# A change to a kernel

A Trainium2 kernel in raw Bass. Each change is traced through the code before it is run; then its result is given, and at the end why.

## The inputs

From the reference program:

~~~python
D_MODEL = 1024
BATCH = 1
SEQ = 256
DEPTH = 2
D_MIX = D_MODEL
SSD_INNER = D_MODEL // 2
SSD_HEAD_DIM = 64
SSD_HEADS = SSD_INNER // SSD_HEAD_DIM
SSD_GROUPS = 2
SSD_HEADS_PER_GROUP = SSD_HEADS // SSD_GROUPS
SSD_STATE = 64
SSD_CONV = 4
SSD_CHUNK = 128
SSD_CONV_DIM = SSD_INNER + 2 * SSD_GROUPS * SSD_STATE
DT_MIN = 0.001
DT_MAX = 0.1
MLA_HEADS = 4
MLA_Q_RANK = D_MODEL // 4
MLA_KV_RANK = D_MODEL // 8
MLA_NOPE = 64
MLA_ROPE = 32
MLA_V = 64
MLA_OUT = MLA_HEADS * MLA_V
MLA_SCALE = (MLA_NOPE + MLA_ROPE) ** -0.5
MLA_Q_BLOCK = 128
ROPE_THETA = 10000.0
GM_GROUPS = 4
GM_GROUP_DIM = 64
GM_WIDTH = GM_GROUPS * GM_GROUP_DIM
GM_CHUNK = 128
IN_SIZES = (SSD_INNER, SSD_INNER, SSD_GROUPS * SSD_STATE, SSD_GROUPS * SSD_STATE, SSD_HEADS,
            MLA_Q_RANK, MLA_KV_RANK, MLA_ROPE, GM_WIDTH, GM_WIDTH)
D_IN = sum(IN_SIZES)
D_FF = 2816
N_EXPERTS = 8
TOP_K = 2
DN_ALPHA = (2 * DEPTH) ** 0.25
DN_BETA = (8 * DEPTH) ** -0.25
LN_EPS = 1e-5
RMS_EPS = 1e-6
def setup_inputs(seed=0):
    out = dict(first_inputs(seed))
    for name, value in second_inputs(seed + 1).items():
        if name != "x":
            out[name + "_2"] = value
    return out
def setup_inputs(seed=0):
    import zlib
    import numpy as np
    out = dict(_drawn_inputs(seed))
    spreads = {}
    factors = {'ssd_conv_b': 3.813,
     'ssd_d': 4.956,
     'ssd_norm_w': 4.964,
     'mla_q_norm': 8.0,
     'mla_kv_norm': 8.0,
     'gm_ln_g': 8.0,
     'gm_ln_b': 8.0,
     'b_mod_2': 3.017,
     'norm_mix_2': 8.0,
     'moba_q_norm_2': 8.0,
     'moba_k_norm_2': 8.0,
     'moba_out_norm_2': 8.0,
     'diff_q_norm_2': 8.0,
     'diff_k_norm_2': 8.0,
     'diff_lambda_2': 4.617,
     'diff_subln_2': 8.0,
     'norm_ffn_2': 7.094}
    for name, (base, spread) in spreads.items():
        noise = np.random.default_rng([zlib.crc32(name.encode()), seed]).standard_normal(out[name].shape)
        drawn = base * np.exp(spread * noise) if base else spread * noise
        out[name] = __import__('jax').numpy.asarray(drawn.astype(out[name].dtype))
    for name, factor in factors.items():
        out[name] = (out[name] * factor).astype(out[name].dtype)
    return out
~~~

## The kernel

This version passes the check below. Parts that the changes do not touch are left out, as marked.

~~~python
from contextlib import ExitStack, nullcontext
import concourse.bass as bass
from concourse import mybir
F32 = mybir.dt.float32
I32 = mybir.dt.int32
F32R = mybir.dt.float32r
KEEP, WIDE = mybir.dt.bfloat16, 256
ALU = mybir.AluOpType
ACT = mybir.ActivationFunctionType
AXX = mybir.AxisListType.X
ALPHA = (2 * 2) ** 0.25
LAM_INIT = [0.2, 0.35550906759096926]
# ... lines 13 to 54 left out
        before, self.held[b] = self.held[b], key
# ... lines 56 to 59 left out
def hybrid_kernel(nc, a, out):
    ctx = ExitStack()
    with ctx:
# ... lines 63 to 85 left out
        XN, xl = sb_over("XN", [128, 2, 1024], "xl")
# ... lines 87 to 102 left out
        both = sb("both", [128, 16])
# ... lines 104 to 138 left out
        bank = [ctx.enter_context(nc.psum_tensor(f"bank{i}", [128, 512], F32)) for i in range(8)]
# ... lines 140 to 159 left out
        XNf = XN[:, :, :].rearrange("p t c -> p (t c)")
# ... lines 161 to 348 left out
        main, many, few = Signals("main"), Signals("many"), Signals("few")
# ... lines 350 to 355 left out
        signals = [*main.all(), *many.all(), *few.all(), s_acc, s_pool, *s_drain, *s_ring, s_c2, s_cst, s_x, s_pa, s_pb, s_pd,
# ... lines 357 to 390 left out
        def tensor_program(pe):
# ... lines 392 to 410 left out
            def busy(n, *free, ps=None):
                ps = ps or Y[0][0]
                for z in free:
                    pe.wait_ge(*at(*z))
                for _ in range(n):
                    pe.matmul(ps[:, :], ones.bitcast(KEEP)[:, 0:128], cst[:, 0:WIDE].bitcast(KEEP), start=True, stop=True)
            def gemv(key):
# ... lines 418 to 422 left out
                for k in range(2):
                    col = 2 * p + k + (0 if m < 4 else 8)
                    for i in range(8):
                        x = pe.matmul(ps[:, 64 * i:64 * i + 64], w[:, k, 128 * i:128 * i + 128], bc(csil[:, col:col + 1], [128, 64]), start=p == 0 and k == 0 and i == 0, stop=False)
                        if i % 4 == 3:
                            busy(1, ps=Y[1][1])
                x.then_inc(*main.prod(("mod used", m, j, p)))
            def first_gate(p):
                key = "mod", 0, 2, p
                w = ring[where[key] % NS][:, :].rearrange("p (k c) -> p k c", k=2)
                if p == 0:
                    pe.wait_ge(*at("pB"))
                    for h in range(2):
                        psum2("gatesum", 0, h)
                pe.wait_ge(*at("arrived", where[key]))
                for k in range(2):
                    for h in range(2):
                        x = pe.matmul(R2.of("gatesum", 0, h)[:, :], bc(csil[:, 2 * p + k:2 * p + k + 1], [128, 128]), w[:, k, 512 * h:512 * h + 512],
                                      start=p == 0 and k == 0, stop=False)
                x.then_inc(*main.prod(("mod used", 0, 2, p)))
                if p == 3:
                    pe.wait_ge(*at("bias", 0, 2))
                    for h in range(2):
                        x = pe.matmul(R2.of("gatesum", 0, h)[:, :], ones, acc_of(2)[:, 512 * h:512 * h + 512], start=False, stop=True)
                        x.then_inc(*main.small(("gatesum", 0, h), ("sum", 0, 2)))
            def first_sum(j):
                ps, v = Y[0][j], acc_of(j)
                pe.wait_ge(*at("acc", 0, j))
                for i in range(8):
                    x = pe.matmul(ps[:, 64 * i:64 * i + 64], v[:, 128 * i:128 * i + 128], ones[:, 0:64], start=False, stop=i == 7)
                x.then_inc(*main.small(("sum", 0, j)))
            def together(m):
                ps = psum("together", m)
                for j in range(2):
                    pe.wait_ge(*at("acc", m, j))
                    for i in range(8):
                        x = pe.matmul(ps[:, 8 * j + i:8 * j + i + 128], sums_at(m, j)[0][:, 128 * i:128 * i + 128], ones, start=True, stop=True)
                x.then_inc(*main.small(("sum", m, 0), ("sum", m, 1)))
            def summed(place):
                for m, j in sums.get(place, []):
                    if (m, j) == (0, 2):
                        continue
                    v = sums_at(m, j)[0]
                    if j < 2:
                        ps = psum("sum", m, j)
                        pe.wait_ge(*at("acc", m, j))
                        for i in range(8):
                            x = pe.matmul(ps[:, i:i + 128], v[:, 128 * i:128 * i + 128], ones, start=True, stop=True)
                        x.then_inc(*main.small(("sum", m, j)))
                    else:
                        pe.wait_ge(*at("acc", m, j))
                        for h in range(2):
                            ps = psum("gatesum", m, h)
                            x = pe.matmul(ps[:, :], ones, v[:, 512 * h:512 * h + 512], start=True, stop=True)
                            x.then_inc(*main.small(("gatesum", m, h), ("sum", m, j)))
            def to_features(key, src, ready, steps=range(4), second_half=None, take=psum, fill=0, between=(), s=main):
                ban = {}
                if fill:
                    ban[steps[0]] = take(*key, steps[0])
                    busy(fill, ps=ban[steps[0]])
                for t in range(2):
                    for z in between if t else ():
                        busy(8, z)
                    for name in ready[t]:
                        pe.wait_ge(*at(*name))
                    for kk in steps:
                        if t and kk == 2 and second_half:
                            pe.wait_ge(*at(*second_half))
                        if kk not in ban:
                            ban[kk] = take(*key, kk)
                        for i in range(2):
                            kc = 2 * kk + i
                            x = pe.transpose(ban[kk][:, 256 * i + 128 * t:256 * i + 128 * t + 128], src[:, t, 128 * kc:128 * kc + 128], ident)
                        if t:
                            x.then_inc(*s.turn((*key, "turned", kk)))
            def out_block(name, l, i, y_free, first, tiles):
                if 0 in tiles:
                    summed(turn_of[name, l, i])
                    pe.wait_ge(*at("y", name, l, i))
                for z in y_free:
                    pe.wait_ge(*at(*z))
                for t in tiles:
                    x = out_products(name, l, i, t, first, False)
                if 1 in tiles:
                    x.then_inc(*main.prod(("use", "main", (name, l, i))))
            def out_products(name, l, i, t, first, last, steps=range(2)):
                wh, wl = weights(main, name, l, i)
                for k in steps:
                    kc, z = 2 * i + k, slice(128 * t, 128 * t + 128)
                    for h in range(2):
                        c = slice(1024 * k + 512 * h, 1024 * k + 512 * h + 512)
                        x = product(Y[t][h][:, :], hh[:, kc, z], yl[:, kc, z], wh[:, c], wl[:, c], first and k == 0, last and k == 1)
                return x
            def last_blocks(name, l, *blocks):
                for i in blocks:
                    summed(turn_of[name, l, i])
                for t in range(2):
                    for h, i in ([(h, i) for i in blocks for h in range(2)] if t == 0 else [(h, i) for h in range(2) for i in blocks]):
                        if t == 0 and h == 0:
                            pe.wait_ge(*at("y", name, l, i))
                        wh, wl = weights(main, name, l, i)
                        for k in range(2):
                            kc, z, c = 2 * i + k, slice(128 * t, 128 * t + 128), slice(1024 * k + 512 * h, 1024 * k + 512 * h + 512)
                            x = product(Y[t][h][:, :], hh[:, kc, z], yl[:, kc, z], wh[:, c], wl[:, c], False, i == blocks[-1] and k == 1)
                        if i == blocks[-1]:
                            x.then_inc(*main.prod(("Y", name, l, t, h), *([("use", "main", (name, l, i))] if t and h else [])))
                        elif t and h:
                            x.then_inc(*main.prod(("use", "main", (name, l, i))))
            def swiglu(s, keys, m, y_free):
                groups, unready = [(key, g) for key in keys for g in range(6)], [0, 1, 2, 3]
                for G, (key, g) in enumerate(groups):
                    for n in ("w1", "w3"):
                        up(s, key, g, n, m, unready)
                    if G:
                        before, b = groups[G - 1]
                        last = G == len(groups) - 1
                        for i in results_of(b)[:1 if last else 2]:
                            down(s, before, i, range(2), y_free[before])
                last_down(s, key)
            def up(s, key, g, n, m, unready):
                if n == "w1" and key[0] != "moe" and (*key, n, g, 0) not in FIRST:
# ... lines 544 to 647 left out
            def mixer1(l, m):
# ... lines 649 to 843 left out
                to_features((*M, "yT"), YK, late, range(2, 4), fill=6)
                whole_block(2, [(*M, "mla")] + [("free", *key) for key in R2.held if key], True)
                R2.start()
                to_features((*M, "yT"), YK, [[(*M, "ssd")]] * 2, range(2))
                whole_block(3, [], False)
                last_blocks("wout", l, 0, 1)
            def mixer2(l, m):
# ... lines 851 to 920 left out
                if l == 0:
                    busy(12)
# ... lines 923 to 935 left out
                to_features((*M, "yT"), YK, [[(*M, "diff")]] * 2, range(2, 4), take=psum2)
# ... lines 937 to 949 left out
                to_features((*M, "yT"), YK, [[(*M, "moba", 0)]] * 2, (0,))
# ... lines 951 to 955 left out
                to_features((*M, "yT"), YK, [[(*M, "moba", 1)]] * 2, (1,))
# ... lines 957 to 963 left out
            def rows_turned(t, half):
# ... lines 965 to 967 left out
                for k in range(4):
                    x = pe.transpose(ps[:, 128 * k:128 * k + 128], XN[:, t, 512 * half + 128 * k:512 * half + 128 * k + 128], ident)
# ... lines 970 to 977 left out
            def router():
# ... lines 979 to 988 left out
                busy(5, ("r", 2, 0, 0))
# ... lines 990 to 996 left out
            def gather_first(q):
# ... lines 998 to 1002 left out
                for k in range(2):
                    kc = 2 * q + k
                    for t in range(2):
                        x = pe.matmul(ps[:, 128 * k:128 * k + 128], XN[:, t, 128 * kc:128 * kc + 128], ga_F[:, 0, t, 1, :], start=t == 0, stop=t == 1)
                x.then_inc(*main.small(("few", "gathered", 0, q)))
            def moe_all():
                to_features(("h", 3), XN, [[], []], s=many)
                y_free = {("moe", e): [("r", 2, t, h) if e == 0 else ("many", e - 1, "kept", t, h) for t in range(2) for h in range(2)] for e in range(8)}
                swiglu(many, [("moe", e) for e in range(8)], 3, y_free)
            def moe_picked():
# ... lines 1013 to 1069 left out
                def scatter(e, t):
                    for h in range(2):
                        ps, z = psum("scatter", e, t, h), slice(512 * h, 512 * h + 512)
                        if t == 0:
                            pe.wait_ge(*at("few", "GT", e))
                            pe.wait_ge(*at("few", "y", e, h))
                        if e == 7:
                            x = pe.matmul(ps[:, :], GT[:, 1, 128 * t:128 * t + 128].bitcast(F32), yg[:, z], start=True, stop=True)
                            x.then_inc(*s.small(("few", "scattered", e, t, h)))
                            continue
                        pe.matmul(ps[:, :], GT[:, e % 2, 128 * t:128 * t + 128], yh[:, z], start=True, stop=False)
                        x = pe.matmul(ps[:, :], GT[:, e % 2, 128 * t:128 * t + 128], ylo[:, z], start=False, stop=True)
                        x.then_inc(*s.small(("few", "scattered", e, t, h)))
                for G in range(49):
                    e, g = divmod(G, 6)
                    if e < 8:
# ... lines 1086 to 1089 left out
                        if g in (1, 2) and e:
                            scatter(e - 1, g - 1)
# ... lines 1092 to 1098 left out
                scatter(7, 0)
                scatter(7, 1)
                busy(4)
# ... lines 1102 to 1106 left out
            busy(11, ps=Y[1][1])
            gemv(ON_PE[0])
            pe.wait_ge(*at("pD rows"))
            x = pe.transpose(Y[1][0][:, 0:80], prmD[0:80, :], ident[0:80, 0:80])
            x.then_inc(*main.turn(("pD turned",)))
            to_features(("h", 0), XN, [[("xn", 0, 0)], [("xn", 0, 1)]])
            busy(24, ps=Y[1][1])
            gemv(ON_PE[1])
            first_sum(0)
            busy(28, ps=Y[1][1])
            first_sum(1)
            pe.wait_ge(*at("pA rows"))
            pe.wait_ge(*at("pB rows"))
            pe.wait_ge(*at("pD"))
            pe.transpose(Y[1][0][:, 128:210], prmA[0:82, :], ident[0:82, 0:82])
            x = pe.transpose(Y[1][0][:, 256:292], prmB[0:36, :], ident[0:36, 0:36])
            x.then_inc(*main.turn(("pA turned",), ("pB turned",)))
            busy(3, ps=Y[1][1])
            mixer1(0, 0)
            summed((0, "end"))
            together(1)
            to_features(("h", 1), XN, [[("xn", 1, 0)], [("xn", 1, 1, 0)]], second_half=("xn", 1, 1, 1))
            busy(2, ("r", 0, 0, 0))
            swiglu(main, [("ffn", 0)], 1, {("ffn", 0): [("r", 0, t, h) for t in range(2) for h in range(2)]})
            summed((1, "end"))
            together(2)
            to_features(("h", 2), XN, [[("xn", 2, 0)], [("xn", 2, 1, 0)]], second_half=("xn", 2, 1, 1))
            busy(2, ("r", 1, 0, 0))
            mixer1(1, 2)
            summed((2, "end"))
            router()
            busy(3)
            for q in range(4):
                gather_first(q)
            pe.wait_ge(*at("flag"))
            n = pe.value_load(flag[0:1, 0:1], min_val=0, max_val=256)
            state = R.i, list(R.held)
            with pe.If(n < 129):
                moe_picked()
                for z in (few.prod, few.turn, few.small):
                    pe.wait_ge(*z.last())
            R.i, R.held = state[0], list(state[1])
            with pe.Else():
                moe_all()
                for z in (many.prod, many.turn, many.small):
                    pe.wait_ge(*z.last())
                for t in range(2):
                    for h in range(2):
                        pe.wait_ge(*at("many", 7, "kept", t, h))
            pe.drain().then_inc(*s_drain[0](("drained", 0)))
            R.held = [None] * 4
            for e in range(2):
                pe.wait_ge(*at("drained", e))
            for l in range(2):
                m = 4 + 2 * l
                if l:
                    together(m)
                else:
                    summed((m, "start"))
                    busy(6)
                    busy(4, ("x", 4, 0, 1))
                to_features(("h", m), XN, [[("n", m, 0)], [("n", m, 1, 0)]], second_half=("n", m, 1, 1), between=() if l else (("ln", 4, 1, "var"), ("x", 4, 1, 0)))
                busy(2, *([("r", 5, 0, 0)] if l else []))
                mixer2(l, m)
                summed((m, "end"))
                together(m + 1)
                to_features(("h", m + 1), XN, [[("n", m + 1, 0)], [("n", m + 1, 1, 0)]], second_half=("n", m + 1, 1, 1))
                busy(2, ("r", m, 0, 0))
                swiglu(main, [("ffn2", l)], m + 1, {("ffn2", l): [("r", m, t, h) for t in range(2) for h in range(2)]})
                summed((m + 1, "end"))
        def mla_heads(l):
            M = ("m1", l)
            return [dict(qk=[(qTm[:, h, :], kTm[:, h, :])], v=lambda t, h=h: Vtok[:, t, h, :], out=lambda t, h=h: ov1[:, t, h, :],
                         w=[(*M, nm, hp) for nm in ("qT", "kT") for hp in range(2)] if h == 0 else [], wv=[]) for h in range(4)]
        def qk(gi, h):
            return QK[64 * (h % 2):64 * (h % 2) + 64, gi, h // 2, :]
        def moba_heads(l):
            M = ("m2", l)
            return [dict(qk=[(qk(0, h), qk(1, h))], v=lambda t, h=h: VT[:, t, 64 * h:64 * h + 64], n=64, dst=YK[:, :, 64 * h:64 * h + 64],
                         w=[(*M, "group", g, h // 4) for g in range(2)] if h % 4 == 0 else [],
                         wv=[(*M, "v", h // 4)] if h % 4 == 0 else []) for h in range(8)]
        def diff_heads(l):
            M = ("m2", l)
            return [dict(qk=[(qk(2, 2 * h), qk(3, 2 * h)), (qk(2, 2 * h + 1), qk(3, 2 * h + 1))],
                         v=lambda t, h=h: VT[:, t, 512 + 128 * h:640 + 128 * h], n=128, dst=YK[:, :, 512 + 128 * h:640 + 128 * h],
                         w=[(*M, "group", g, h // 2) for g in (2, 3)] if h % 2 == 0 else [],
                         wv=[(*M, "v", 2 + h // 2)] if h % 2 == 0 else [], lam=lam[:, l:l + 1]) for h in range(4)]
        def sums_of(A, i, c):
            if A[-1] == "diff":
                return stat(4, *A, "sum", i)[:, 2 * c:2 * c + 2]
            n = 4 if A[-1] == "mla" else 8
            return stat(2 * n, *A, "sums").rearrange("p (t h) -> p t h", t=2)[:, :, i]
        def scalar_program(act):
            done, roots = [0], {}
            def high_halves(s, upto):
                while done[0] <= upto:
                    i = done[0]
                    n = where[split[i]]
                    act.wait_ge(*at("arrived", n))
                    if i >= NH:
                        j = i - NH
                        if moe0 <= j <= moe1 < i:
                            act.wait_ge(*at("drained", 0))
                        else:
                            act.wait_ge(*at("use", used_in(s, j), split[j]))
                    z = 1344 if split[i][0] == "win" and split[i][2] == 2048 else SLOT
                    act.activation(ring_hi[i % NH][:, 0:z], ring[n % NS][:, 0:z], ACT.Copy).then_inc(*s.hi(("hi", home(s, i), i)))
                    done[0] += 1
            def sd(name, ss):
                act.wait_ge(*at(*name, "var"))
                act.activation(ss, ss, ACT.Sqrt).then_inc(*main.act((*name, "sd")))
            def summed(place):
                for m, j in sums.get(place, []):
                    if j == 2:
                        for h in range(2):
                            act.wait_ge(*at("gatesum", m, h))
                            if h == 0 and m >= NG:
                                act.wait_ge(*at("r", m - NG, 1, 1))
                            ps = R2.of("gatesum", 0, h) if m == 0 else R.of("gatesum", m, h)
                            act.activation(gate[m % NG][:, 512 * h:512 * h + 512], ps[:, :], ACT.Identity, bias=(ones[:, 0:1] if m < 4 else 0.0)).then_inc(
                                *main.act(("gate", m, h), ("free", "gatesum", m, h)))
# ... lines 1228 to 1236 left out
            def layer_norm(i):
                roots_next()
                for t in range(2):
                    mv = stat(4, "ln", i)[:, 2 * t:2 * t + 2]
                    act.wait_ge(*at("ln", i, t, "var"))
                    act.activation(mv[:, 1:2], mv[:, 1:2], ACT.Sqrt, bias=eps[:, 0:1]).then_inc(*main.act(("ln", i, t, "sd")))
                    if i and t == 0:
                        act.wait_ge(*at("ln", i, 0, "offset"))
                        act.activation(XN[:, 0, :], XN[:, 0, :], ACT.Identity, bias=stat(1, "ln offset", i), scale=mv[:, 1:2]).then_inc(*main.act(("xn", i, 0)))
                together(i)
            def rms_rows(m, ready, between=None):
                roots_next()
                ss = stat(4, "rms", m)
                for t in range(2):
                    for h in range(2):
                        c, v = slice(512 * h, 512 * h + 512), ss[:, 2 * t + h:2 * t + h + 1]
                        act.wait_ge(*at(*ready(t, h)))
                        act.activation(XN[:, t, c], X[:, t, c], ACT.Square, accum_out=v).then_inc(*main.act())
# ... lines 1255 to 1260 left out
                    if t == 0:
                        act.wait_ge(*at("rms", m, 0, "root"))
                        act.activation(XN[:, 0, :], X[:, 0, :], ACT.Copy, scale=ss[:, 1:2]).then_inc(*main.act(("n", m, 0)))
                        if between:
                            between(1)
# ... lines 1266 to 1348 left out
            def mixer1(l, m):
# ... lines 1350 to 1430 left out
                def time_steps():
# ... lines 1432 to 1434 left out
                    act.activation(dt_, u_, ACT.Ln, bias=ones[:, 0:1]).then_inc(*main.act((*M, "ln")))
# ... lines 1436 to 1618 left out
            def router():
# ... lines 1620 to 1623 left out
                def root(t):
                    v = stat(4, "ln", 3)[:, 2 * t + 1:2 * t + 2]
                    act.wait_ge(*at("ln", 3, t, "var"))
                    act.activation(v, v, ACT.Sqrt, bias=eps[:, 0:1]).then_inc(*main.act(("ln", 3, t, "sd")))
                roots_next()
                root(0)
# ... lines 1630 to 1632 left out
                root(1)
                for t in range(2):
                    act.wait_ge(*at("router rows turned", t, 1))
                    act.wait_ge(*at("ln", 3, t, "offset"))
                    act.activation(XN[:, t, :], XN[:, t, :], ACT.Identity, bias=stat(2, "ln offset", 3)[:, t:t + 1], scale=stat(4, "ln", 3)[:, 2 * t + 1:2 * t + 2]).then_inc(
# ... lines 1638 to 1651 left out
            def moe_all():
                act.wait_ge(*at("few", "hg", 0, "low", 3))
                modulated(3, many)
                swiglu(many, *[("moe", e) for e in range(8)])
            def moe_picked():
# ... lines 1657 to 1690 left out
                def group(G):
# ... lines 1692 to 1705 left out
                    if G == 1:
                        act.activation(xh, XN[:, :, :], ACT.Copy).then_inc(*s.act(("few", "xh")))
# ... lines 1708 to 1788 left out
            with act.Else():
                moe_all()
                for z in (many.hi, many.act):
# ... lines 1792 to 1794 left out
            def experts_root(t):
                v = stat(4, "ln", 4)[:, 2 * t + 1:2 * t + 2]
                act.wait_ge(*at("ln", 4, t, "var"))
                act.activation(v, v, ACT.Sqrt, bias=eps[:, 0:1]).then_inc(*main.act(("ln", 4, t, "sd")))
# ... lines 1799 to 1812 left out
        def vector_program(dve):
# ... lines 1814 to 1889 left out
            def rstd(name, ss, n, eps):
                settled()
                dve.tensor_scalar(ss, ss, 1.0 / n, eps, ALU.mult, ALU.add).then_inc(*vec((*name, "var")))
                dve.wait_ge(*at(*name, "sd"))
                dve.reciprocal(ss, ss).then_inc(*vec())
            def statistics(i, t, h, src, ready):
                dve.wait_ge(*at(*ready))
                dve.bn_stats(stat(12, "ln bs", i, t)[:, 6 * h:6 * h + 6], src[:, t, 512 * h:512 * h + 512]).then_inc(*vec())
            def spread(i, t):
                mv = stat(4, "ln", i).rearrange("p (t c) -> p t c", t=2)
                settled()
                dve.bn_aggr(mv[:, t, :], stat(12, "ln bs", i, t)).then_inc(*vec(("ln", i, t, "var")))
            def root_of(i, t):
                mv = stat(4, "ln", i).rearrange("p (t c) -> p t c", t=2)
                dve.wait_ge(*at("ln", i, t, "sd"))
# ... lines 1905 to 1907 left out
            def offset(i):
                mv = root_of(i, 0)
                dve.scalar_tensor_tensor(stat(1, "ln offset", i), mv[:, 0, 0:1], -1.0, mv[:, 0, 1:2], ALU.mult, ALU.mult).then_inc(*vec(("ln", i, 0, "offset")))
            def normalized(i, t, src):
                mv = root_of(i, t)
                for h in range(2):
                    c = slice(512 * h, 512 * h + 512)
                    dve.tensor_scalar(XN[:, t, c], src[:, t, c], mv[:, t, 0:1], mv[:, t, 1:2], ALU.subtract, ALU.mult).then_inc(
                        *vec(("xn", i, t, h), *([("xn", i, t)] if h else [])))
            def layer_rows(i, rows, tiles=range(2), s=main):
                dve.wait_ge(*at("ln rows", i))
                for t in tiles:
                    dve.wait_ge(*at("xn", i, t))
                    dve.tensor_tensor(X[:, t, :], XN[:, t, :], rows[:, 0, :], ALU.mult).then_inc(*s.vec())
                    dve.wait_ge(*s.vec.last())
                    dve.tensor_tensor(X[:, t, :], X[:, t, :], rows[:, 1, :], ALU.add).then_inc(*s.vec(("x", i, t)))
            def root(m, t):
                v = stat(4, "rms", m)[:, 2 * t + 1:2 * t + 2]
                dve.wait_ge(*at("rms", m, t, "sd"))
                dve.reciprocal(v, v).then_inc(*vec(("rms", m, t, "root")))
                return v
            def scaled(m):
                v = root(m, 1)
                settled()
                for h in range(2):
                    c = slice(512 * h, 512 * h + 512)
                    dve.tensor_scalar(XN[:, 1, c], X[:, 1, c], v, None, ALU.mult).then_inc(*vec(("n", m, 1, h)))
# ... lines 1935 to 1959 left out
            def residual(m, t, h, y_of, ready, s=main):
# ... lines 1961 to 1964 left out
                dve.tensor_tensor(XN[:, t, c], y_of(t, h), gate[m % NG][:, c], ALU.mult).then_inc(*s.vec())
                dve.wait_ge(*s.vec.last())
                if m < 4:
                    x = dve.scalar_tensor_tensor(XN[:, t, c], X[:, t, c], ALPHA, XN[:, t, c], ALU.mult, ALU.add)
                else:
                    x = dve.tensor_tensor(X[:, t, c], X[:, t, c], XN[:, t, c], ALU.add)
                x.then_inc(*s.vec(("r", m, t, h)))
            def boundary(m, y_of, ready):
                for t in range(2):
                    for h in range(2):
                        residual(m, t, h, y_of, ready)
                        statistics(m + 1, t, h, XN, ("r", m, t, h))
# ... lines 1977 to 1979 left out
                normalized(m + 1, 1, XN)
            def rms_boundary(m, y_of, ready):
# ... lines 1982 to 1984 left out
                root(m + 1, 0)
# ... lines 1986 to 2027 left out
            def kept(e):
                for t in range(2):
                    for h in range(2):
                        dve.wait_ge(*at("many", "moe", e, "result", t, h) if e == 7 else at("many", "moe", e, "down", 10, t))
# ... lines 2032 to 2034 left out
                        else:
                            dve.wait_ge(*at("many", e - 1, "kept", t, h))
                            x = dve.scalar_tensor_tensor(YK[:, t, c], Y[t][h][:, :], sc, YK[:, t, c], ALU.mult, ALU.add)
                        x.then_inc(*many.vec(("many", e, "kept", t, h)))
# ... lines 2039 to 2084 left out
            def mixer1(l, m):
# ... lines 2086 to 2134 left out
                def time_steps_after():
# ... lines 2136 to 2146 left out
                    dve.wait_ge(*at(*M, "ln"))
# ... lines 2148 to 2157 left out
                def gates_spread():
# ... lines 2159 to 2168 left out
                    dve.tensor_scalar(mv[:, 1:4:2], mv[:, 1:4:2], 1e-5, None, ALU.add).then_inc(*vec((*M, "gv", "var")))
# ... lines 2170 to 2318 left out
            def mixer2(l, m):
# ... lines 2320 to 2329 left out
                def variance(gi):
                    ss = stat(16, *M, "qk", gi)
                    settled()
                    dve.tensor_scalar(ss, ss, 1.0 / 64, 1e-6, ALU.mult, ALU.add).then_inc(*vec((*M, "qk", gi, "var")))
# ... lines 2334 to 2355 left out
                def half_sums(half):
# ... lines 2357 to 2360 left out
                    dve.tensor_scalar(ss, ss, 1.0 / 64, 1e-6, ALU.mult, ALU.add).then_inc(*vec((*M, "moba", half, "var")))
# ... lines 2362 to 2368 left out
                def diff_variance():
                    ss = stat(8, *M, "diff", "ss")
                    dve.wait_ge(*at(*M, "diff", "o", 3))
                    dve.tensor_scalar(ss, ss, 1.0 / 128, 1e-6, ALU.mult, ALU.add).then_inc(*vec((*M, "diff", "var")))
# ... lines 2373 to 2455 left out
            def router():
# ... lines 2457 to 2471 left out
                dve.wait_ge(*at("ln rows", 3))
                dve.wait_ge(*at("xn", 3, 0))
                dve.tensor_tensor(X[:, 0, :], XN[:, 0, :], YK[:, 0, :], ALU.mult).then_inc(*vec())
                dve.wait_ge(*at("places' numbers"))
                dve.wait_ge(*at("router"))
                for t in range(2):
                    x = dve.scalar_tensor_tensor(lg[:, t, :], R.of("router")[:, 8 * t:8 * t + 8], stat(4, "ln", 3)[:, 2 * t + 1:2 * t + 2], eq[:, t, :], ALU.mult, ALU.add)
# ... lines 2479 to 2500 left out
                dve.tensor_tensor(X[:, 1, :], XN[:, 1, :], YK[:, 0, :], ALU.mult).then_inc(*vec())
# ... lines 2502 to 2524 left out
            def to_router():
                def shifted(t):
                    mv = stat(4, "ln", 3)
                    dve.wait_ge(*at("ln", 3, t, "sd"))
                    dve.reciprocal(mv[:, 2 * t + 1:2 * t + 2], mv[:, 2 * t + 1:2 * t + 2]).then_inc(*vec())
                    settled()
                    off = stat(2, "ln offset", 3)[:, t:t + 1]
                    dve.scalar_tensor_tensor(off, mv[:, 2 * t:2 * t + 1], -1.0, mv[:, 2 * t + 1:2 * t + 2], ALU.mult, ALU.mult).then_inc(*vec(("ln", 3, t, "offset")))
                    settled()
                    dve.scalar_tensor_tensor(eq[:, t, :], rall[:, 0:8], off, rall[:, 8:16], ALU.mult, ALU.add).then_inc(*vec())
                for t in range(2):
                    for h in range(2):
                        residual(2, t, h, sums_in, lambda t, h: [("Y", "wout", 1, t, h)])
                        statistics(3, t, h, XN, ("r", 2, t, h))
# ... lines 2539 to 2545 left out
            def sums_spread(t, h, s):
                dve.wait_ge(*s.vec.last())
                dve.bn_stats(stat(12, "ln bs", 4, t)[:, 6 * h:6 * h + 6], XN[:, t, 512 * h:512 * h + 512]).then_inc(*s.vec())
            def experts_tile(t, rows):
                mv = stat(4, "ln", 4)
                if t == 0:
                    spread(4, 0)
                dve.wait_ge(*at("ln rows", 4))
                settled()
                dve.scalar_tensor_tensor(X[:, t, :], XN[:, t, :], mv[:, 2 * t:2 * t + 1], rows[:, 0, :], ALU.subtract, ALU.mult).then_inc(*vec())
# ... lines 2556 to 2559 left out
            def moe_all():
                settled()
                modulated(3, many)
                dve.tensor_tensor(X[:, 1, :], X[:, 1, :], YK[:, 1, :], ALU.add).then_inc(*many.vec())
                swiglu(many, *[("moe", e) for e in range(8)])
                for t in range(2):
                    for h in range(2):
                        residual(3, t, h, lambda t, h: YK[:, t, 512 * h:512 * h + 512], lambda t, h: [("many", 7, "kept", t, h)], many)
                        sums_spread(t, h, many)
            def moe_picked():
# ... lines 2570 to 2595 left out
                        z = slice(512 * h, 512 * h + 512)
                        dve.wait_ge(*at("few", "yh", e, h))
                        dve.tensor_tensor(ylo[:, z], Y[e % 2][h][:, :], yh[:, z].bitcast(F32), ALU.subtract).then_inc(*s.vec(("few", "y", e, h)))
                def turn(G):
                    c = 256 * len(results_of(G % 6))
                    z = slice(512 * (G % 2), 512 * (G % 2) + c)
                    dve.wait_ge(*at("few", "uh", G))
                    dve.tensor_tensor(ulf[:, z], R.of("u", G)[:, 0:c], uhf[:, z].bitcast(F32), ALU.subtract).then_inc(
                        *s.vec(("few", "uT", G), ("free", "u", G)))
                def group(G):
                    e, g = divmod(G, 6)
                    p, c = e // 2 + 1, 256 * len(results_of(g))
                    low_halves(s, feeds(s, ("moe", e, "w1", g, 0)))
                    if G:
                        turn(G - 1)
                    if g in (2, 3) and e:
                        scatter(e - 1, g - 2)
                    if g == 5 and e % 2 == 0:
                        low_rows(e + 1, 0)
                    low_halves(s, feeds(s, ("moe", e, "w1", g, halves_of(g)[-1])))
                    if g == 1 and e:
                        results(e - 1)
                    if G == 2:
                        dve.tensor_tensor(X[:, 1, :], X[:, 1, :], YK[:, 1, :], ALU.add).then_inc(*few.vec())
                    if e == 7 and g in (4, 5):
                        weighed(g - 4)
                    if G == 2:
                        dve.wait_ge(*at("few", "xh"))
                        dve.wait_ge(*at("few", "gathered", 0, 3))
                        dve.tensor_tensor(xl[:, :, :], XN[:, :, :], xh.bitcast(F32), ALU.subtract).then_inc(*s.vec(("few", "xl")))
                    low_halves(s, feeds(s, ("moe", e, "w3", g, 0)))
                    low_halves(s, feeds(s, ("moe", e, "w3", g, halves_of(g)[-1])))
                    dve.wait_ge(*at("few", "silu", G))
                    dve.wait_ge(*at("few", "up", G, "w3"))
                    if G:
                        dve.wait_ge(*at("few", "u turned", G - 1))
                    dve.tensor_tensor(U[:, 0:c], su[:, 0:c], R.of("up", G, "w3")[:, 0:c], ALU.mult).then_inc(*s.vec(("few", "u", G), ("free", "up", G, "w3")))
                    if g == 1 and e % 2 == 0:
                        places(p)
                    if g == 5 and e % 2 == 0:
                        low_rows(e + 1, 1)
                    if g == 1 and e % 2 and e < 7:
                        for half in range(2):
                            low_rows(e + 1, half)
                def down(G, after):
                    e, g = divmod(G, 6)
                    for i in results_of(g):
                        low_halves(s, feeds(s, ("moe", e, "w2", i)))
                        if after % 6 == 4 and after // 6 % 2 == 0:
                            p = after // 12 + 1
                            rows_of(p, 2 + i % 2, experts_of(p))
                def weighed(t):
                    for h in range(2):
                        c = slice(512 * h, 512 * h + 512)
                        dve.wait_ge(*at("gate", 3, h))
                        dve.wait_ge(*at("free", "scatter", 6, t, h))
# ... lines 2652 to 2659 stand in the diff
                            x = dve.scalar_tensor_tensor(XN[:, t, c], ps[:, :], comb[:, t, e:e + 1], YK[:, t, c], ALU.mult, ALU.add)
                        elif e == 0:
                            x = dve.tensor_scalar(YK[:, t, c], ps[:, :], comb[:, t, e:e + 1], None, ALU.mult)
                        else:
                            dve.wait_ge(*at("free", "scatter", e - 1, t, h))
                            x = dve.scalar_tensor_tensor(YK[:, t, c], ps[:, :], comb[:, t, e:e + 1], YK[:, t, c], ALU.mult, ALU.add)
                        x.then_inc(*s.vec(("free", "scatter", e, t, h)))
                        if e == 7:
                            sums_spread(t, h, s)
                def last_results():
                    dve.wait_ge(*at("few", "scattered", 6, 1, 1))
                    dve.wait_ge(*at("few", "down", 47))
                    for h in range(2):
                        z = slice(512 * h, 512 * h + 512)
                        dve.tensor_tensor(yg[:, z], Y[1][h][:, :], gate[0][:, z], ALU.mult).then_inc(*s.vec(("few", "y", 7, h)))
                for G in range(49):
                    if G < 48:
                        group(G)
                    else:
                        turn(G - 1)
                    if G:
# ... lines 2681 to 2687 stand in the diff
            for t in range(2):
                for h in range(2):
                    statistics(0, t, h, X, ("x",))
                spread(0, t)
            for t in range(2):
                normalized(0, t, X)
            for _ in range(3):
                gemv(mods_left.pop(0))
            parameters("pD", pD, Y[1][0][:, 0:80])
            for _ in range(3):
                gemv(mods_left.pop(0))
            summed((0, "start"))
            modulated(0)
            low_halves(main, 1)
            parameters("pA", pA, Y[1][0][:, 128:210])
            parameters("pB", pB, Y[1][0][:, 256:292])
            mixer1(0, 0)
            summed((0, "end"))
            boundary(0, sums_in, lambda t, h: [("Y", "wout", 0, t, h)])
            together(1)
            modulated(1)
            swiglu(main, ("ffn", 0))
            summed((1, "end"))
            boundary(1, sums_in, lambda t, h: [("main", "ffn", 0, "result", t, h)])
            together(2)
            modulated(2)
            mixer1(1, 2)
            summed((2, "end"))
            to_router()
            router()
            summed((3, "router"))
            first_rows()
            low_halves(main, moe0 + EARLY - 1)
            n = dve.value_load(flag[0:1, 0:1], min_val=0, max_val=256)
# ... lines 2722 to 2732 stand in the diff
            with dve.If(n < 129):
                joined(few, moe_picked())
            done[0] = begun
            mods_left[:], s_acc.n = summed_up
# ... lines 2737 to 2743 stand in the diff
                    together(m)
                else:
                    scaled(4)
                    summed((m, "start"))
                modulated(m)
                mixer2(l, m)
                caught_up("ffn2", l, "w1", 0, 0)
                summed((m, "end"))
                rms_boundary(m, sums_in, lambda t, h: [("Y", "wout2", l, t, h)])
                together(m + 1)
                modulated(m + 1)
                swiglu(main, ("ffn2", l))
                summed((m + 1, "end"))
                if l == 0:
                    rms_boundary(5, sums_in, lambda t, h: [("main", "ffn2", 0, "result", t, h)])
            for t in range(2):
                for h in range(2):
                    residual(7, t, h, sums_in, lambda t, h: [("main", "ffn2", 1, "result", t, h)])
        def gpsimd_program(pool):
            def row(dst, src, landed):
                pool.dma_start(dst, src.partition_broadcast(128)).then_inc(*landed)
            def bias(m, *js):
                for j in js:
                    v, before = sums_at(m, j)
                    if before:
                        pool.wait_ge(*at("sum", *before))
                    elif m:
                        pool.wait_ge(*at("Y", "wout" if m == 2 else "wout2", 0, 1, 1))
                    landed = s_bias["own" if m not in (2, 6) or m == 2 and j == 2 else "yt" if m == 2 else "qk", j]
                    pool.memset(v, 0.0).then_inc(*s_pool())
                    pool.wait_ge(*s_pool.last())
                    src = a["ada_b"][m // 2, m % 2] if m < 4 else a["b_mod_2"][(m - 4) // 2, 3072 * (m % 2):3072 * (m % 2) + 3072]
                    pool.dma_start(v[0:1, :], src[1024 * j:1024 * j + 1024].rearrange("(o n) -> o n", o=1)).then_inc(*landed(("bias", m, j)))
            def ln_rows(i, rows, g, b):
                landed = s_rows["YK" if rows is YK else "QK" if rows is rows1 else "YT"]
                row(rows[:, 0, :], g, landed())
                row(rows[:, 1, :], b, landed(("ln rows", i)))
            def spatial_rows(l):
                row(gmr[:, 0, :], a["gm_ln_g"][l], s_ws())
                row(gmr[:, 1, :], a["gm_ln_b"][l], s_ws())
                pool.dma_start(wsr[:, :, :], a["gm_w_s"][l].rearrange("g t s -> t g s")).then_inc(*s_ws(("ws", l)))
            def latent_weights(l):
                pool.dma_start(mlaw[:, 0:768].rearrange("p (k c) -> p k c", k=2), krows(a["mla_w_qb"][l])).then_inc(*s_mla())
                pool.dma_start(mlaw[:, 768:1280], a["mla_w_kvb"][l]).then_inc(*s_mla(("mlaw", l)))
            def edges(l):
                if l:
                    pool.wait_ge(*at("sum", 2, 1))
                pool.memset(xc[:, :, 0:3], 0.0).then_inc(*s_pool(("m1", l, "edges")))
            def angles():
                ang, kk_, rr_, rc_ = (PT[:, z:z + 16].rearrange("p (t c) -> p t c", t=2) for z in (512, 528, 544, 576))
                posf = PT[:, 572:574]
                TWO_PI, MAGIC, PI = 6.283185307179586, 12582912.0, 3.1415925
                C1, C2 = 6.28125, 0.0019350051879882812
                pool.wait_ge(*at("cst"))
                pool.wait_ge(*at("angles' rows"))
                pool.tensor_copy(posf[:, :], pos[:, :]).then_inc(*s_pool())
# ... lines 2800 to 2890 left out
        def sync_program(sp):
# ... lines 2892 to 2927 left out
            with sp.Else():
                for n in range(first, last + 1):
                    load(many, n)
# ... lines 2931 to 3003 left out
~~~

## The check

Each version is built for the chip and then run in the instruction-level simulator with its race detector on. The run must end, and the outputs must be finite and agree with the reference within bounds. A version can fail by a data race, a semaphore race, a deadlock, NaN or inf, wrong values, a read of memory that it has not written, or a refusal by the build. The simulator fills memory that was never written with NaN and refuses most reads of bytes that still belong to an earlier tile.

## Change 1, to the kernel above

~~~diff
--- before.py
+++ after.py
@@ -2652,8 +2652,10 @@
                         dve.tensor_tensor(YK[:, t, c], YK[:, t, c], gate[0][:, c], ALU.mult).then_inc(*s.vec())
                         dve.wait_ge(*s.vec.last())
                         dve.scalar_tensor_tensor(YK[:, t, c], X[:, t, c], ALPHA, YK[:, t, c], ALU.mult, ALU.add).then_inc(*s.vec())
-                def scatter(e, t):
+                def scatter(e, t, between=None):
                     for h in range(2):
+                        if h and between:
+                            between()
                         c, ps = slice(512 * h, 512 * h + 512), R.of("scatter", e, t, h)
                         dve.wait_ge(*at("few", "scattered", e, t, h))
                         if e == 7:
@@ -2681,7 +2683,7 @@
                         down(G - 1, G)
                 last_results()
                 scatter(7, 0)
-                return lambda: scatter(7, 1)
+                return lambda first_root: scatter(7, 1, first_root)
             def parameters(nm, dst, ps):
                 dve.wait_ge(*at(nm + " turned"))
                 dve.tensor_copy(dst[:, :], ps).then_inc(*vec((nm,)))
@@ -2722,11 +2724,10 @@
             def joined(s, second_tile):
                 dve.wait_ge(*s.vec.last())
                 experts_tile(0, YTr)
-                second_tile()
+                second_tile(lambda: root(4, 0))
                 for z in (s.lo, s.vec):
                     dve.wait_ge(*z.last())
                 spread(4, 1)
-                root(4, 0)
                 experts_tile(1, YTr)
                 dve.drain().then_inc(*s_drain[2](("drained", 2), *(("r", 3, t, h) for t in range(2) for h in range(2))))
             begun, summed_up, counts = done[0], (list(mods_left), s_acc.n), (main.vec.n, s_drain[2].n)
@@ -2737,7 +2738,7 @@
             main.vec.n, s_drain[2].n = counts
             with dve.Else():
                 moe_all()
-                joined(many, lambda: None)
+                joined(many, lambda first_root: first_root())
             for l in range(2):
                 m = 4 + 2 * l
                 if l:
~~~

### Trace

1. Hunks in order.
 - a: `scatter(e, t, between=None)` on the vector queue gains a call before its h=1 half. It touches XN/YK tile t, the PSUM banks `R.of("scatter", e, t, h)` and `few.vec`.
 - b: the value returned by `moe_picked` now takes a callable.
 - c: `joined` hands `root(4, 0)` to the second tile and drops its own call after `spread(4, 1)`. This touches `stat(4,"rms",4)[:,1:2]` and `main.vec`.
 - d: the other branch passes `lambda first_root: first_root()`.

2. Are all callers well formed? In `group`, `scatter(e - 1, g - 2)` leaves `between` None, so nothing changes there. `scatter(7, 0)` likewise. `scatter(7, 1, first_root)` calls once, at h=1. The many branch calls once. Each branch therefore executes `root(4, 0)` exactly once, with the same reciprocal and operand as before.

3. Do the counters agree between branches? `main.vec.n, s_drain[2].n = counts` rewinds before Else. Let the count after `experts_tile(0, YTr)` be V. In the few branch, root takes V+1 and spread(4,1) takes V+2. The scatter halves count on `few.vec`, as does `sums_spread(t, h, s)`. In the many branch, root takes V+1 and spread V+2. The names `("rms",4,0,"root")` and `("ln",4,1,"var")` swap values, identically on both paths, and one queue increments them in that order.

4. Is the wait inside root satisfiable at the new place? It needs `("rms",4,0,"sd")` from the scalar queue. The inputs of that chain are the variance from `spread(4, 0)` and the rows of X tile 0, both made by `experts_tile(0)`, which still precedes `second_tile`. The scalar code calls `between(1)` only after `act.wait_ge(*at("rms", m, 0, "root"))`. If that callable is `experts_root(1)`, its wait on `("ln",4,1,"var")` follows the root, so tile 1 is not needed for tile 0. The calling lines 1799 to 1812 and the square root at 1255 to 1260 are left out.

5. Could the tensor queue close a cycle? Its `scatter(7, 1)` waits on `("few","GT",7)` and `("few","y",7,h)` only for t=0, and the latter is issued in `last_results`, before joined. Thus `("few","scattered",7,1,1)` does not need the moved reciprocal on the printed lines. A scalar wait on `("drained", 0)` sits in `high_halves`; no printed line puts it before tile 0's root.

6. Data in SBUF: once root fires, the scalar queue writes `XN[:, 0, :]` as `("n",4,0)`. Meanwhile the vector queue at e=7, t=1, h=1 writes `XN[:, 1, 512:1024]` and reads YK tile 1, `comb` and the bank. The tiles are disjoint. The vector reads of XN tile 0 ended before `("x",4,0)`, on which the squares depend. The statistic column differs from the `"ln"` columns.

7. Same-engine hazards: the reciprocal is in place after the cross-engine wait. The h=1 scatter does not read its result. `spread(4, 1)` begins with `settled()`, and `for z in (s.lo, s.vec)` still waits for the last `bn_stats` on `few.vec` before aggregation. The Trainium skill's VectorE page warns that the DRAIN after every DVE op does not make a same-engine read-after-write safe; these waits cover it.

8. PSUM: does the earlier `("n",4,0)` release the tensor queue too soon? Formerly root followed the wait on `s.vec.last()`, so it implied that all scatter banks had been read. Now it implies only halves up to (7,1,0). The tensor queue sets `R.held = [None] * 4`, waits on drained 0 and 1, and `to_features(("h", 4), ...)` writes four banks on t=0 after `("n",4,0)`. `between` waits on `("ln",4,1,"var")` only for t=1. A read of bank (7,1,1) needs some other guard.

9. Is there such a guard? `summed((4, "start"))` precedes those transposes and would take rotating banks after `("acc", 4, j)` alone. The printed vector code has no gemv between the branch and that place, so if (4,0) and (4,1) stand there, the passing kernel already writes such banks without the help of root. The many branch has explicit `("many", 7, "kept", t, h)` waits; no few counterpart is printed, and lines 1102 to 1106, after `busy(4)`, are left out. The printed lines neither show the guard nor disprove it, and the sum use argues that reuse does not hang on root.

10. If that guard waits for the last scatter before the drain, a cycle would need the scalar chain of step 4 to wait on drained 0. No printed line shows that.

11. Weighing: counts, names, SBUF and same-engine order close. The riskiest access is the tensor queue's reuse of bank (7,1,1), a possible data race, with a deadlock behind it. The forecast is a pass, resting on release of the scatter banks independently of `("n",4,0)`; the SBUF side is closed by the disjoint tiles of step 6.

Verdict before the run: it passes the check (chance of passing: 66 in 100).

### Result

The version failed with a data race.

~~~text
PsumBankConflict: PSUM bank conflict (core 0): PE WRITE(bank6) and the earlier DVE READ(bank6) both use PSUM bank 6, partitions 0-31, and nothing orders them: the earlier instruction is DVE instruction #1084 and engine PE is only synchronized with DVE instructions through #1083.
Prior Instruction I-8215 : DVE TensorScalarPtr wait:S[s_few_small]>=48 out=[dt.float32@XN_set+1536:[[2048, 128], [1, 512]]] in=[dt.float32@bank6_set:[[512, 128], [1, 512]], dt.float32@comb_set+15:[[16, 128], [1, 1]], dt.float32@YK_set+1536:[[2048, 128], [1, 512]]] op0=AluOpType.mult reverse0=False op1=AluOpType.add reverse1=False apply_transpose=False is_tensor_scalar_addr=False is_scalar_tensor_tensor=True is_tensor_tensor_scan=False negate_second_output=False  update:S[s_few_vec]++1
Current Instruction I-29473 :  PE Matmult out=[dt.float32@bank6_set:[[512, 128], [1, 128]]] in=[dt.float32@cst_set:[[1096, 128], [1, 128]], dt.float32@XN_set+768:[[2048, 128], [1, 128]]] start_tensor_calc=True stop_tensor_calc=True is_transpose=True tile_size=(128, 128) tile_position=(0, 0) 
~~~

## Trying a fix

Step 8 found it. Prior DVE #1084 is scatter (7, 1, 1): it reads bank6 and writes `XN_set+1536`. The PE transpose reads `XN_set+768`, tile 0 chunk 6, so kk=3, after `("n", 4, 0)`. PE knows DVE through #1083 only. It needs a later event, common to both branches.

~~~diff
--- before.py
+++ after.py
@@ -1166,4 +1166,5 @@
                     busy(6)
                     busy(4, ("x", 4, 0, 1))
+                    pe.wait_ge(*at("ln", 4, 1, "var"))
                 to_features(("h", m), XN, [[("n", m, 0)], [("n", m, 1, 0)]], second_half=("n", m, 1, 1), between=() if l else (("ln", 4, 1, "var"), ("x", 4, 1, 0)))
                 busy(2, *([("r", 5, 0, 0)] if l else []))
~~~

`spread(4, 1)` runs after the wait for `s.vec.last()`, so its `("ln", 4, 1, "var")` covers every scatter read before any transpose, and both branches count it on `main.vec`. It needs the moved root and the already issued scatters, nothing later from PE, so no cycle shows. The early root stays. The remaining risk is another engine that relied on the old order, or a bank taken in `summed((4, "start"))` before this wait, though the run flagged none first. Chance of passing: 86 in 100.

The patched version passed the check.

The run confirms that ordering the transposes after `("ln", 4, 1, "var")` removes the race, and that the moved `root(4, 0)` then closes no cycle; the patched version was not run on a chip. The patch cures the fault. It gives up the overlap of all four tile 0 transpose steps with the last scatter half, its statistics and `spread(4, 1)`, though the message asks this for `kk = 3` alone. No other printed place needs mending.

## Why change 1 failed

A PSUM bank may be written by the tensor queue once it waits for the vector queue's last read of it, by that read's own signal or by that of a later compute instruction or drain on the vector queue. The Trainium skill's PSUM page gives the reason: TensorE and VectorE in one bank and quadrant at once raise `PSUM_COLLISION` and spoil reads.

Before the change `root(4, 0)` followed `dve.wait_ge(*z.last())`, so the chain through the reciprocal to `("n", 4, 0)` also carried the end of that read.

A chip is exposed if the two overlap; the Copy of 1024 columns leaves some time between them. Not run.

The trace in hindsight. Step 8 reached the exact pair. Step 9 then let it go: "The printed lines neither show the guard nor disprove it, and the sum use argues that reuse does not hang on root." It assumed that banks taken by `summed` include the last scatter bank, which nothing printed says, and it turned a possible write to some bank into evidence about this one.

The printed lines did not settle it, because lines 1102 to 1106 and the body of `psum` are left out, but they leaned towards a race. From `pe.drain()` to the `t = 0` transposes the printed waits are `("drained", 0)`, `("drained", 1)`, what `summed` waits for, `("x", 4, 0, 1)` and `("n", 4, 0)`. None that is printed comes after the vector read, and `few.small` at the branch's end counts the tensor queue's own work. The many branch carries explicit `kept` waits, whereas the printed part of the few branch shows none, and the message confirms that nothing left out ordered the last read.

Step 11 carried the same assumption into the forecast. The deadlock it kept as a second fault is not met: the patched version keeps the moved `root` and ends.

To carry over. When a signal is moved ahead of a PSUM read on its own queue, list every consumer ordered through that signal and check that each later writer of the bank still waits for the read's own signal or for one ordered after it. `R.held = [None] * 4` forgets holders and orders nothing.
